# A change to a kernel

A Trainium2 kernel in raw Bass. Each change is traced through the code before it is run; then its result is given, and at the end why.

## The inputs

From the reference program:

~~~python
D_MODEL = 1024
BATCH = 1
SEQ = 256
DEPTH = 1
POOL_WINDOWS = (2, 4, 8, 16)
POOL_WIDTH = D_MODEL // 2
POOL_GROUP = POOL_WIDTH // len(POOL_WINDOWS)
HEAD_DIM = 64
N_HEADS = (D_MODEL // 2) // HEAD_DIM
N_KV_HEADS = 2
ATTN_WIDTH = N_HEADS * HEAD_DIM
KV_WIDTH = N_KV_HEADS * HEAD_DIM
WINDOW = 128
BLOCK = 128
ROPE_THETA = 500000.0
ROT_DIM = HEAD_DIM // 4
MIX_WIDTH = POOL_WIDTH + ATTN_WIDTH
IN_WIDTH = POOL_WIDTH + ATTN_WIDTH + 2 * KV_WIDTH
D_FF = 2816
EPS = 1e-6
NEG_INF = -1e30
CHUNK = 64
Q_BLOCK = 128
N_MEM = 256
SSD_HEADS = 16
SSD_HEAD_DIM = 64
SSD_D_INNER = SSD_HEADS * SSD_HEAD_DIM
SSD_GROUPS = 4
SSD_STATE = 128
SSD_CONV = 4
SSD_XBC = SSD_D_INNER + 2 * SSD_GROUPS * SSD_STATE
MLA_HEADS = 16
MLA_Q_RANK = 384
MLA_KV_RANK = 256
MLA_NOPE = 64
MLA_ROPE = 32
MLA_V = 64
ROPE_THETA_2 = 10000.0
MIX_WIDTH_2 = SSD_D_INNER + MLA_HEADS * MLA_V
IN_SSD = SSD_D_INNER + SSD_XBC + SSD_HEADS
IN_MLA = MLA_Q_RANK + MLA_KV_RANK + MLA_ROPE
MEM_HEADS = 4
def setup_inputs(seed=0):
    out = dict(first_inputs(seed))
    for name, value in second_inputs(seed + 1).items():
        if name != "x":
            out[name + "_2"] = value
    return out
def setup_inputs(seed=0):
    import zlib
    import numpy as np
    out = dict(_drawn_inputs(seed))
    spreads = {}
    factors = {'sinks': 5.391,
     'ffn2_post': 3.181,
     'norm_mix_w_2': 4.384,
     'ssd_conv_b_2': 8.0,
     'ssd_norm_w_2': 6.729,
     'mla_q_norm_w_2': 8.0,
     'mla_kv_norm_w_2': 8.0,
     'norm_memx_w_2': 8.0,
     'norm_mem_w_2': 8.0,
     'norm_ffn_w_2': 6.183,
     'ffn_conv_b_2': 26.319,
     'norm_final_w_2': 22.069,
     'ssd_d_2': 24.293}
    for name, (base, spread) in spreads.items():
        noise = np.random.default_rng([zlib.crc32(name.encode()), seed]).standard_normal(out[name].shape)
        drawn = base * np.exp(spread * noise) if base else spread * noise
        out[name] = __import__('jax').numpy.asarray(drawn.astype(out[name].dtype))
    for name, factor in factors.items():
        out[name] = (out[name] * factor).astype(out[name].dtype)
    return out
~~~

## The kernel

This version passes the check below. Parts that the changes do not touch are left out, as marked.

~~~python
from contextlib import ExitStack
import numpy as np
import concourse.bass as bass
from concourse import mybir
F32 = mybir.dt.float32
F32R = mybir.dt.float32r
BF16 = mybir.dt.bfloat16
I32 = mybir.dt.int32
ACT = mybir.ActivationFunctionType
ALU = mybir.AluOpType
AX = mybir.AxisListType
P = 128
TT = 2
S = TT * P
D = 1024
KT = D // P
DFF = 2816
EPS = 1e-6
# ... lines 19 to 23 left out
SH, SP_, SG, SN = 16, 64, 4, 128
# ... lines 25 to 33 left out
FC = 256
NCH = DFF // FC
RING = 3
UW = 2048
LAYERS = [("f0", 3 * NCH), ("win", 5), ("wout", 4), ("f1", 3 * NCH), ("in2", 15), ("qup", 3),
          ("kvup", 2), ("out_ssd", 4), ("out_mla", 4), ("mk", 4), ("mv", 4), ("mq", 4), ("mo", 4),
          ("f2", 3 * NCH)]
U0, _n = {}, 0
for _name, _k in LAYERS:
# ... lines 43 to 48 stand in the diff
NIDX = {n: i for i, (n, _) in enumerate(NORMS)}
BY_TILE = ("f0", "win", "f1", "in2", "f2")
TILE_ENDS = ("f0", "wout", "f1", "mo", "f2")
SCALE_FIRST = ("wout", "out_ssd", "mk", "mq")
GROUPS = [("swa", g, (1, 2), 4, HD) for g in range(2)] + [("mla", g, (1, 2), 4, MV) for g in range(4)] \
    + [("mem", g, (2, 2), 2, MEMD) for g in range(2)]
ROWS, _at = {}, {0: 0, 1: 0, 2: 0, 3: 0}
for _name, _tile, _k in [("mix_pre", 0, 8), ("ffn2_pre", 0, 8), ("norm_mix_w_2", 0, 8),
# ... lines 57 to 75 left out
C_ID, C_TRI, C_GT, C_BAND, C_MASK, C_FREQ = 0, 128, 256, 384, 384 + 4 * 384, 384 + 4 * 384 + 256
NFREQ = ROT1 // 2 + ROT2 // 2
C_N = C_FREQ + NFREQ
def constants():
# ... lines 80 to 85 left out
    for g, w in enumerate(POOL_WINDOWS):
        m = ((t[:, None] <= t[None, :]) & (t[:, None] > t[None, :] - w)) / np.minimum(t + 1, w)[None, :]
        m = m - np.eye(S)
        at = C_BAND + g * 384
# ... lines 90 to 93 left out
    f1 = THETA1 ** (-np.arange(0, ROT1, 2) / ROT1)
# ... lines 95 to 102 left out
def two_blocks(nc, a, consts, mla_rows, out):
    with ExitStack() as ctx:
        def sb(name, shape, dt=F32):
            return ctx.enter_context(nc.sbuf_tensor(name, shape, dt))
        def sem(name):
            return ctx.enter_context(nc.semaphore(name))
        raw = [sb(f"raw{i}", [P, UW]) for i in range(RING)]
        w_hi = [sb(f"w_hi{i}", [P, UW], F32R) for i in range(RING)]
        w_lo = [sb(f"w_lo{i}", [P, UW], F32R) for i in range(RING)]
        X = sb("X", [P, TT, D])
        xs = sb("xs", [P, TT, D])
        xT_hi = sb("xT_hi", [P, KT, S], F32R)
        xT_lo = sb("xT_lo", [P, KT, S], F32R)
        hT_hi = sb("hT_hi", [P, 2, S], F32R)
        hT_lo = sb("hT_lo", [P, 2, S], F32R)
# ... lines 118 to 129 left out
        post_ssq = sb("post_ssq", [P, TT])
        half_ssq = sb("half_ssq", [P, TT, 2])
        post_rstd = sb("post_rstd", [P, TT])
# ... lines 133 to 144 left out
        sink_exp = sb("sink_exp", [P, 2, TT, 4])
        p_sum = sb("p_sum", [P, 2, TT, 4])
        den = sb("den", [P, 2, TT, 4])
        rec = sb("rec", [P, 2, TT, 4])
# ... lines 149 to 154 stand in the diff
            if len(dims) == 2:
                return v.rearrange("p (a b) -> p a b", a=dims[0])
            if len(dims) == 3:
# ... lines 158 to 195 left out
        PROB = {"swa": (9728, 12800, 1536), "mla": (4448, 9568, 1536), "mem": (12288, 14336, 1024)}
        def prob(gi):
            at, _, n = PROB[GROUPS[gi][0]]
            return view(at + gi % 2 * n, n)
        def prob_T(gi):
            _, at, n = PROB[GROUPS[gi][0]]
            return view(at + gi % 2 * n, n)
        ps = ctx.enter_context(nc.psum_tensor("ps", [P, 8, 512], F32))
        dn = ps[:, 4:8, :].rearrange("p (t h) n -> p t (h n)", t=TT)
# ... lines 205 to 216 left out
        weights_in = [sem(f"weights_in{i}") for i in range(RING)]
        (rounded, resid, unit_used) = map(sem, ("rounded", "resid", "unit_used"))
        x_in = [sem(f"x_in{t}") for t in range(TT)]
        (small_in, pos_in, ident_in, rows_in, gain_in, mem_in, mask_rows_in, out_written) = map(sem, (
            "small_in", "pos_in", "ident_in", "rows_in", "gain_in", "mem_in", "mask_rows_in", "out_written"))
        (cols_ps, cols_ready, consts_bf, half_ready) = map(sem, ("cols_ps", "cols_ready", "consts_bf", "half_ready"))
        (ang_ready, trig_ready) = map(sem, ("ang_ready", "trig_ready"))
        (ssq_done, rstd_done, scaled, xt_ps, xt_hi, xt_lo) = map(sem, (
# ... lines 225 to 237 stand in the diff
            "rope1_done", "k_pad_done", "qT1_ps", "kT1_ps", "qT1_ready", "kT1_ready"))
        (sc_ps, negm_ready, p_ready, pT_ps, pT_ready, o_ps, o_ready) = map(sem, (
            "sc_ps", "negm_ready", "p_ready", "pT_ps", "pT_ready", "o_ps", "o_ready"))
        (in2_act, in2_dve, xbT_ps, conv_first, conv_tap, xbc_ready) = map(sem, (
            "in2_act", "in2_dve", "xbT_ps", "conv_first", "conv_tap", "xbc_ready"))
        (dt_arg, dt_exp, adt_ready, dt_ready, cum_ps, cum_exp, cb_ps, cbm_ready) = map(sem, (
            "dt_arg", "dt_exp", "adt_ready", "dt_ready", "cum_ps", "cum_exp", "cb_ps", "cbm_ready"))
        off_read, side_added = sem("off_read"), sem("side_added")
        (xs_ps, xs_tok_ready, xdt_ready, skip_ready, xd_end_ready, steps_ready, dm_ps, dm_exp, dm_masked, y_ps,
         off_ps, y_ready) = map(sem, ("xs_ps", "xs_tok_ready", "xdt_ready", "skip_ready", "xd_end_ready",
                                      "steps_ready", "dm_ps", "dm_exp", "dm_masked", "y_ps", "off_ps", "y_ready"))
        (q2_act, q2_dve, kv_ps, kv_act, kv_dve, k_rope_done, k_rope_spread, rope2_done, mT_ps, mT_act,
         mT_dve) = map(sem, ("q2_act", "q2_dve", "kv_ps", "kv_act", "kv_dve", "k_rope_done",
                             "k_rope_spread", "rope2_done", "mT_ps", "mT_act", "mT_dve"))
        (m_act, m_dve, m3_ps, m3_act, m3_dve) = map(sem, ("m_act", "m_dve", "m3_ps", "m3_act", "m3_dve"))
        (act_step, dve_step, pool_step) = map(sem, ("act_step", "dve_step", "pool_step"))
        def kt_of(name):
            parts = dict(NORMS)[name]
            return -(-sum(parts) // P) if parts else KT
        def kts(name, k=0):
# ... lines 258 to 264 stand in the diff
            return sum(TT * len(dict(NORMS)[n]) for n in REAL[:REAL.index(name) + 1])
        END = {name: U0[name] + n for name, n in LAYERS}
        TURN_BANK = {n: 4 if n in ("f0", "win", "f1", "in2", "f2") else 0 for n, _ in NORMS}
        XU = ["f0", "wout", "f1", "out_ssd", "out_mla", "mo", "f2"]
        POST = ["f0", "wout", "f1", "final"]
        POST_SCALE = {"f0": 2.0, "wout": 1.0, "f1": 2.0, "final": 1.0}
        XS_OF = {"f0": 0, "win": 1, "f1": 2, "in2": 3, "mq": 5, "f2": 6}
        def hT_n(fc):
# ... lines 273 to 278 stand in the diff
            if U0["qup"] <= u < U0["kvup"]:
                return 3 * 512
            return UW
        mem_parts = {"f0": [X], "win": [X], "f1": [X], "in2": [X], "mq": [X], "f2": [X], "mk": [xs],
                     "wout": [pool_y, o1], "out_ssd": [y_ssd[:, :, g * 256:(g + 1) * 256] for g in range(4)],
# ... lines 284 to 293 left out
        def _(sp):
            def load(k, dst_src, c=0):
                if not isinstance(c, int) or k + 3 * c >= RING:
                    sp.wait_ge(resid, 3 * c + (k - RING + 1))
                for dst, src in dst_src:
                    sp.dma_start(dst, src).then_inc(weights_in[k % RING], 16)
# ... lines 300 to 342 left out
            two_row_tiles("wout", a["w_out"][0])
# ... lines 344 to 364 left out
            two_row_tiles("mo", a["w_mem_o_2"][0])
            feed_forward("f2", a["w_ffn_up_2"][0], a["w_ffn_down_2"][0])
            for t in range(TT):
                sp.wait_ge(x_ready, 2 * len(XU) + t + 1)
                sp.dma_start(out[0].rearrange("(t p) n -> p t n", p=P)[:, t, :], xs[:, t, :]).then_inc(out_written, 16)
            sp.wait_ge(out_written, 16 * TT)
        @block.scalar
        def _(act):
# ... lines 373 to 378 left out
            act.dma_start(rows_f0[:, :], a["ffn1_pre"][0].rearrange("(r n) -> r n", n=P)).then_inc(ident_in, 16)
            def split(k, c=0):
                if isinstance(c, int) and k + 3 * c >= UNITS:
# ... lines 382 to 390 stand in the diff
                act.activation(w_hi[0][:, UW // 2:UW], raw[0][:, UW // 2:UW], ACT.Copy).then_inc(rounded, 1)
            def squares(name, tiles=range(TT)):
                parts = dict(NORMS)[name]
                if parts:
                    for i, src in enumerate(mem_parts[name]):
                        n, at = parts[i], sum(parts[:i])
                        for t in tiles:
                            if name in BY_TILE:
                                if XS_OF[name]:
                                    act.wait_ge(x_ready, 2 * XS_OF[name] - 1 + t)
                                else:
                                    act.wait_ge(x_in[t], 16)
                            elif name in XS_OF:
                                act.wait_ge(x_ready, 2 * XS_OF[name])
                            dst = xs[:, t, at:at + n]
                            if name == "mk":
                                dst = junk[:, :]
                                act.wait_ge(post_ssq_done, 4 * POST.index("f1") + 4)
# ... lines 409 to 411 left out
            def turned(name, first, n):
                parts = dict(NORMS)[name]
                for k in range(first, first + n):
                    act.wait_ge(xt_ps, kts(name, min(k // 2 * 2 + 2, kt_of(name))))
                    src = ps[:, TURN_BANK[name] + k // 2, k % 2 * S:k % 2 * S + S]
                    if parts:
                        g = col(GAIN[name]) + k
                        act.activation(xT_hi[:, k, :], src, ACT.Copy, scale=cols[:, g:g + 1]).then_inc(xt_hi, 1)
                    else:
                        act.activation(xT_hi[:, k, :], src, ACT.Copy).then_inc(xt_hi, 1)
# ... lines 422 to 424 left out
            def turned_tile(name, t):
                for k in range(KT):
                    if k % 2 == 0:
                        act.wait_ge(xt_ps, kts(name, t * KT + k + 2))
                    g = col(GAIN[name]) + k
                    act.activation(xT_hi[:, k, t * P:t * P + P], turn_at(name, t, k), ACT.Copy,
                                   scale=cols[:, g:g + 1]).then_inc(xt_hi, 1)
            def norm_by_tile(name):
                for t in range(TT):
                    turned_tile(name, t)
                    squares(name, (t,))
            def post(name):
                i = POST.index(name)
                src = X if name == "final" else dn
# ... lines 439 to 454 stand in the diff
                        continue
                    if 2 * i + t:
                        act.wait_ge(post_ssq_done, 4 * i + t)
                    act.activation(junk[:, :], src[:, t, :], ACT.Square, scale=POST_SCALE[name] * float(D) ** -0.5,
                                   accum_out=half_ssq[:, t, 0:1]).then_inc(post_ssq_done, 1)
            def rstd_is(name):
                act.wait_ge(rstd_done, REAL.index(name) + 1)
            def chunk(f, conv, k, c, peeled):
                j = c if peeled is None else 0
                fc = f * NCH + (peeled if peeled is not None else 2)
# ... lines 465 to 470 stand in the diff
                    else:
                        act.wait_ge(unit_used, 3 * j + (k + 2))
                    if conv:
                        act.activation(act_in[:, t, :], ps[:, t, :], ACT.Copy, scale=rstd[:, t, 0:1]).then_inc(u_ready, 1)
                    else:
# ... lines 476 to 482 stand in the diff
                    act.wait_ge(uT_ps, j + (n + 1))
                    act.wait_ge(taps_ready, j + (n + 1))
                    for q in range(4):
                        act.activation(conv_y[:, q, :], ps[:, 2 + q // 2, q % 2 * S:q % 2 * S + S], ACT.Identity,
                                       bias=conv_now[:, 6 + q // 2, q % 2:q % 2 + 1],
                                       scale=conv_now[:, 4 + q // 2, q % 2:q % 2 + 1]).then_inc(tap2, 1)
                    act.wait_ge(tap0, 4 * j + (4 * n + 4))
                    act.activation(silu_g[:, :, :], conv_y[:, 0:2, :], ACT.Silu).then_inc(conv_silu, 1)
                    act.wait_ge(conv_s, j + (n + 1))
                    if peeled == NCH - 1:
                        act.wait_ge(unit_used, k + 3)
                    act.activation(hT_hi[:, :, :], act_s[:, :, :], ACT.Copy).then_inc(hT_hi_done, 1)
                elif peeled == NCH - 1:
                    for t in range(TT):
                        act.wait_ge(end_hT_ps, TT * f + t + 1)
                        act.activation(hT_half(hT_hi, t), hT_half(ps[:, 2, :].rearrange("p (q n) -> p q n", q=2), t),
                                       ACT.Copy).then_inc(end_hT_hi, 1)
                else:
                    act.wait_ge(hT_ps, j + (hT_n(fc) + 1))
                    act.activation(hT_hi[:, :, :].rearrange("p a b -> p (a b)"), ps[:, 2, :],
                                   ACT.Copy).then_inc(hT_hi_done, 1)
            def feed_forward(f, conv):
                name = f"f{f}"
                u = U0[name]
                if f == 0:
                    act.wait_ge(cols_ps, 1)
                    act.activation(cols[:, COL_F0:COL_F0 + KT], ps[:, 3, 0:KT], ACT.Copy).then_inc(cols_ready, 1)
                    act.wait_ge(cols_ready, 1)
                if f == 0:
                    turned_tile(name, 0)
                    split_first()
                    squares(name, (0,))
                    split(1)
                    turned_tile(name, 1)
                    squares(name, (1,))
                else:
                    norm_by_tile(name)
# ... lines 520 to 535 stand in the diff
            def exps(gi):
                kind, g, nk, hg, dv = GROUPS[gi]
                scale = {"swa": HD ** -0.5, "mla": QK ** -0.5, "mem": MEMD ** -0.5}[kind]
                at = 0
# ... lines 540 to 802 left out
        def _(dve):
# ... lines 804 to 808 left out
            TTn = nc.vector.tensor_tensor
            STT = nc.vector.scalar_tensor_tensor
            def scale_rows(dst, src, factor):
                return nc.vector.tensor_scalar(dst, src, factor, None, ALU.mult)
            def split(k, c=0):
                if isinstance(c, int) and k + 3 * c >= UNITS:
# ... lines 815 to 821 stand in the diff
                TTn(w_lo[0][:, 0:UW // 2], raw[0][:, 0:UW // 2], w_hi[0][:, 0:UW // 2].bitcast(F32),
                    ALU.subtract).then_inc(first_resid, 1)
                dve.wait_ge(rounded, 1)
                TTn(w_lo[0][:, UW // 2:UW], raw[0][:, UW // 2:UW], w_hi[0][:, UW // 2:UW].bitcast(F32),
                    ALU.subtract).then_inc(resid, 1)
            def rstd_is(name):
                dve.wait_ge(rstd_done, REAL.index(name) + 1)
            def scaled_input(name):
                parts = dict(NORMS)[name]
                if name in SCALE_FIRST:
                    rstd_is(name)
                    at = 0
# ... lines 834 to 839 left out
            def turned(name, first, n):
                parts = dict(NORMS)[name]
                for k in range(first, first + n):
                    dve.wait_ge(xt_hi, kts(name, min(k // 2 * 2 + 2, kt_of(name))))
                    src = ps[:, TURN_BANK[name] + k // 2, k % 2 * S:k % 2 * S + S]
                    hi = xT_hi[:, k, :].bitcast(F32)
                    if parts:
                        g = col(GAIN[name]) + k
                        STT(out=xT_lo[:, k, :], in0=src, scalar=cols[:, g:g + 1], in1=hi, op0=ALU.mult,
                            op1=ALU.subtract).then_inc(xt_lo, 1)
                    else:
                        TTn(xT_lo[:, k, :], src, hi, ALU.subtract).then_inc(xt_lo, 1)
# ... lines 852 to 854 left out
            def turned_tile(name, t, first=0, n=KT):
                for k in range(first, first + n):
                    if k % 2 == 0:
                        dve.wait_ge(xt_hi, kts(name, t * KT + k + 2))
# ... lines 859 to 908 stand in the diff
                        STT(out=act_s[:, t, :], in0=ps[:, t, FC:2 * FC], scalar=rstd[:, t, 0:1], in1=silu_g[:, t, :],
# ... lines 910 to 916 stand in the diff
                    for tap, first_done in ((1, tap2), (0, tap1)):
                        back = 2 - tap
                        for q in range(4):
                            dve.wait_ge(first_done, 4 * j + (4 * n + (q // 2 * 2 + 1 if tap == 1 else q) + 1))
                            src = ps[:, 2 + q // 2, q % 2 * S:q % 2 * S + S]
                            STT(out=conv_y[:, q, back:S], in0=src[:, 0:S - back],
                                scalar=conv_now[:, 2 * tap + q // 2, q % 2:q % 2 + 1], in1=conv_y[:, q, back:S],
                                op0=ALU.mult, op1=ALU.add).then_inc(tap1 if tap == 1 else tap0, 1)
                    dve.wait_ge(conv_silu, j + (n + 1))
                    TTn(act_s[:, :, :], silu_g[:, :, :], conv_y[:, 2:4, :], ALU.mult).then_inc(conv_s, 1)
                    dve.wait_ge(hT_hi_done, j + (hT_n(fc) + 1))
                    TTn(hT_lo[:, :, :], act_s[:, :, :], hT_hi[:, :, :].bitcast(F32), ALU.subtract).then_inc(hT_lo_done, 1)
                elif peeled == NCH - 1:
                    for t in range(TT):
                        dve.wait_ge(end_hT_hi, TT * f + t + 1)
                        TTn(hT_half(hT_lo, t), hT_half(ps[:, 2, :].rearrange("p (q n) -> p q n", q=2), t),
                            hT_half(hT_hi, t).bitcast(F32), ALU.subtract).then_inc(end_hT_lo, 1)
                else:
                    dve.wait_ge(hT_hi_done, j + (hT_n(fc) + 1))
                    TTn(hT_lo[:, :, :].rearrange("p a b -> p (a b)"), ps[:, 2, :],
                        hT_hi[:, :, :].rearrange("p a b -> p (a b)").bitcast(F32), ALU.subtract).then_inc(hT_lo_done, 1)
# ... lines 938 to 968 left out
            def feed_forward(f, conv):
                name = f"f{f}"
                u = U0[name]
                if f == 0:
                    dve.wait_ge(cols_ready, 1)
                    turned_tile(name, 0)
                    split_first()
                    split(1)
# ... lines 977 to 991 stand in the diff
            def row_max(gi):
                kind, g, nk, hg, dv = GROUPS[gi]
                scale = {"swa": HD ** -0.5, "mla": QK ** -0.5, "mem": MEMD ** -0.5}[kind]
                at, b = 0, gi % 2
                for t in range(TT):
                    n = nk[t] * P
                    dve.wait_ge(sc_ps, 2 * gi + t + 1)
                    link(nc.vector.tensor_reduce(mx[:, t, 0:hg], banks(0, 3)[:, at:at + hg * n].rearrange(
                        "p (h n) -> p h n", h=hg), AX.X, ALU.max))
                    if kind == "swa":
# ... lines 1002 to 1004 left out
                        TTn(sink_arg[:, b, t, :], sinks, neg_max[:, b, t, :], ALU.add).then_inc(negm_ready, 1)
# ... lines 1006 to 1237 left out
            add_tile("mo", 0)
            add_tile("mo", 1)
# ... lines 1240 to 1244 left out
            for t in range(TT):
                dve.wait_ge(post_ssq_done, 4 * POST.index("final") + t + 1)
                nc.vector.tensor_scalar(post_ssq[:, t:t + 1], half_ssq[:, t, 0:1], EPS * POST_SCALE["final"] ** 2, None,
                                        ALU.add).then_inc(post_sum_done, 1)
            dve.wait_ge(gain_in, 64)
            for t in range(TT):
                dve.wait_ge(post_rstd_done, 2 * POST.index("final") + t + 1)
                STT(out=xs[:, t, :], in0=X[:, t, :], scalar=post_rstd[:, t:t + 1], in1=gain_row[:, :],
                    op0=ALU.mult, op1=ALU.mult).then_inc(x_ready, 1)
        @block.tensor
        def _(pe):
            def product(out_, lhs, rhs, first, last, **kw):
                (lh, ll), (rh, rl) = lhs, rhs
                pe.matmul(out_, lh, rh, start=first, stop=False, **kw)
                pe.matmul(out_, lh, rl, start=False, stop=False, **kw)
                return pe.matmul(out_, ll, rh, start=False, stop=last, **kw)
# ... lines 1261 to 1267 stand in the diff
                src = {"out_mla": o2, "mo": o3, "mla": tail[:, :, T_Q:T_Q + QR + KVR]}.get(name, xs if name in SCALE_FIRST else X)
                for t in range(TT):
                    if name in XS_OF and src is X:
                        if XS_OF[name]:
                            pe.wait_ge(x_ready, 2 * XS_OF[name] - (1 - t if name != "f2" else 0))
                        else:
                            pe.wait_ge(x_in[t], 16)
                    for k in range(first, first + (n or kt_of(name))):
                        ins = pe.transpose(ps[:, TURN_BANK[name] + k // 2, k % 2 * S + t * P:k % 2 * S + t * P + P],
                                           src[:, t, k * P:k * P + P], ident)
                        if t == 1:
                            ins.then_inc(xt_ps, 1)
            def xT_there(name, k):
# ... lines 1281 to 1295 stand in the diff
                    for half in range(2):
                        if t == 0 and half == 0:
                            turn_tile(name, 0)
                        if t == 0 and half == 1:
                            turn_tile(name, 1)
                        for r in range(4):
                            if k == 0 and half == 0 and t == 0 and r < 2:
                                pe.wait_ge(first_resid, 1)
                            elif t == 0:
                                pe.wait_ge(resid, k + half + 1)
                            pe.wait_ge(xt_lo, kts(name, t * KT + 4 * half + r + 1))
                            last = product(ps[:, t, :], xT(4 * half + r, t), wt(k + half, 512 * r, 512),
                                           half == 0 and r == 0, half == 1 and r == 3)
                        if t == 1:
                            last.then_inc(unit_used, 1)
                        elif half == 1 and done0 is not None:
                            last.then_inc(done0, 1)
            def by_rows(name, i):
                k = U0[name] + i
                pe.wait_ge(resid, k + 1)
                for r in range(2):
# ... lines 1317 to 1327 stand in the diff
                        for h in range(2):
                            last = product(dn[:, t, 512 * h:512 * h + 512], xT(2 * i + r, t),
                                           wt(k, 1024 * r + 512 * h, 512), i == 0 and r == 0, i == 3 and r == 1)
                last.then_inc(unit_used, 1)
# ... lines 1332 to 1334 left out
            def turned_result(name):
                for i in range(4):
                    k = U0[name] + i
                    pe.wait_ge(resid, k + 1)
# ... lines 1339 to 1348 left out
            def chunk(k, b, n=512):
                for half in range(2):
                    pe.wait_ge(resid, k + half + 1)
                    for t in range(TT):
                        for r in range(4):
                            last = product(ps[:, b + t, 0:n], xT(4 * half + r, t), wt(k + half, n * r, n),
                                           half == 0 and r == 0, half == 1 and r == 3)
                    last.then_inc(unit_used, 1)
            def narrow(k, b, nk, at, n, stride, end=True):
                pe.wait_ge(resid, k + 1)
# ... lines 1359 to 1362 left out
            def gate_up(k, j, between=None):
                for half in range(2):
                    pe.wait_ge(resid, 3 * j + (k + half + 1))
                    for t in range(TT):
                        if between is not None and half == 0 and t == 1:
                            between()
                        for r in range(4):
                            last = product(ps[:, t, :], xT(4 * half + r, t), wt(k + half, 512 * r, 512),
                                           half == 0 and r == 0, half == 1 and r == 3)
# ... lines 1372 to 1394 stand in the diff
                if t:
                    pe.wait_ge(end_hT_lo, TT * f + 1)
                for q in range(2):
                    last = pe.transpose(ps[:, 2, q * S + t * P:q * S + t * P + P], act_s[:, t, q * P:q * P + P], ident)
                last.then_inc(end_hT_ps, 1)
            def turn(f, conv, j, c):
                if conv:
# ... lines 1402 to 1407 left out
                else:
                    for t in range(TT):
                        pe.wait_ge(s_ready, 2 * j + (2 * (f * NCH + c) + t + 1))
# ... lines 1411 to 1414 left out
            def small_columns():
                pe.wait_ge(rows_in, 16 * (len(ROWS) + 3))
                for i, n in enumerate(ROW_TILES):
                    last = pe.transpose(ps[:, 3, COL_AT[i]:COL_AT[i] + n], rows[0:n, i, :], ident_n(n))
                last.then_inc(cols_ps, 1)
            def feed_forward(f, conv):
                name = f"f{f}"
                u = U0[name]
                n_hT = hT_n(f * NCH)
                first_chunk(name, u, gu_ps)
                if conv:
                    turn(f, conv, 0, 0)
                    gate_up(u + 2, 0)
                else:
                    pe.wait_ge(s_ready, 2 * f * NCH + 1)
# ... lines 1430 to 1441 stand in the diff
                    pe.wait_ge(hT_lo_done, n_hT + NCH - 1)
                    turn(f, conv, 0, NCH - 1)
                    down(k9, 0, n_hT + NCH - 1, False)
# ... lines 1445 to 1460 stand in the diff
                    pe.wait_ge(p_ready, 2 * gi)
                at = 0
                for t in range(TT):
                    n = nk[t] * P
                    keys = slice(0, n)
                    if kind == "swa":
                        per = 512 // n
                        for b in range(hg // per):
                            out_ = banks(0, 3)[:, at + 512 * b:at + 512 * b + 512].rearrange("p (h n) -> p h n", h=per)
# ... lines 1470 to 1547 left out
            for g in range(4):
                at = C_BAND + 384 * g
# ... lines 1550 to 1632 left out
            for i in range(2 * SG):
# ... lines 1634 to 1639 left out
                for h in range(4):
                    at = (4 * g + h) * SP_
# ... lines 1642 to 1723 left out
def kernel(**inputs):
# ... lines 1725 to 1733 left out
    for name, v in zip(("shape_constants", "mla_mask_rows"), constants()):
        arrays[name] = v
        fixed.append(nc.dram_tensor(name, v.shape, F32, kind="ExternalInput").ap())
# ... lines 1737 to 1740 left out
~~~

## The check

Each version is built for the chip and then run in the instruction-level simulator with its race detector on. The run must end, and the outputs must be finite and agree with the reference within bounds. A version can fail by a data race, a semaphore race, a deadlock, NaN or inf, wrong values, a read of memory that it has not written, or a refusal by the build. The simulator fills memory that was never written with NaN and refuses most reads of bytes that still belong to an earlier tile.

## Change 1, to the kernel above

~~~diff
--- before.py
+++ after.py
@@ -43,6 +43,12 @@
     U0[_name] = _n
     _n += _k
 UNITS = _n
+SPARE = {}
+for _name in ("f0", "wout", "f1", "mo"):
+    _end = U0[_name] + dict(LAYERS)[_name]
+    SPARE[_end - 2], SPARE[_end - 1] = RING, RING + 1
+HOME = {u: SPARE.get(u, (u - sum(v < u for v in SPARE)) % RING) for u in range(UNITS)}
+HOME_BEFORE = {u: max((v for v in range(u) if HOME[v] == HOME[u]), default=None) for u in range(UNITS)}
 NORMS = [("f0", (1024,)), ("win", (1024,)), ("wout", (512, 512)), ("f1", (1024,)), ("in2", (1024,)),
          ("mla", (QR, KVR)), ("out_ssd", (256,) * 4), ("out_mla", None), ("mk", (1024,)),
          ("mq", (1024,)), ("mo", None), ("f2", (1024,))]
@@ -149,6 +155,11 @@
         conv_now = sb("conv_now", [P, 8, 2])
         k_rope = sb("k_rope", [P, TT, ROPE])
         sm = sb("sm", [P, 12, TT * SH])
+        with ExitStack() as under_arena:
+            under_arena.enter_context(nc.sbuf_tensor("below_spare", [P, 10592], F32))
+            for i in range(2):
+                w_hi.append(under_arena.enter_context(nc.sbuf_tensor(f"spare_hi{i}", [P, UW], F32R)))
+                w_lo.append(under_arena.enter_context(nc.sbuf_tensor(f"spare_lo{i}", [P, UW], F32R)))
         arena = sb("arena", [P, 18784])
         def view(at, *dims):
             v = arena[:, at:at + int(np.prod(dims))]
@@ -225,13 +236,13 @@
             "ssq_done", "rstd_done", "scaled", "xt_ps", "xt_hi", "xt_lo"))
         (gu_ps, silu_done, s_ready, hT_ps, hT_hi_done, hT_lo_done) = map(sem, (
             "gu_ps", "silu_done", "s_ready", "hT_ps", "hT_hi_done", "hT_lo_done"))
-        (end_hT_ps, end_hT_hi, end_hT_lo, tile0_done) = map(sem, (
-            "end_hT_ps", "end_hT_hi", "end_hT_lo", "tile0_done"))
+        (end_hT_ps, end_hT_hi, end_hT_lo, half_done) = map(sem, (
+            "end_hT_ps", "end_hT_hi", "end_hT_lo", "half_done"))
         (first_rounded, first_resid) = map(sem, ("first_rounded", "first_resid"))
         (u_ready, uT_ps, taps_ready, tap2, tap1, tap0, conv_silu, conv_s) = map(sem, (
             "u_ready", "uT_ps", "taps_ready", "tap2", "tap1", "tap0", "conv_silu", "conv_s"))
-        (post_ssq_done, post_sum_done, post_rstd_done, post_t, x_ready) = map(sem, (
-            "post_ssq_done", "post_sum_done", "post_rstd_done", "post_t", "x_ready"))
+        (post_ssq_done, post_sum_done, post_rstd_done, post_t, x_half, x_ready) = map(sem, (
+            "post_ssq_done", "post_sum_done", "post_rstd_done", "post_t", "x_half", "x_ready"))
         (z1_act, z1_dve, dT_ps, dT_ready, pool_ps, pool_ready) = map(sem, (
             "z1_act", "z1_dve", "dT_ps", "dT_ready", "pool_ps", "pool_ready"))
         (rope1_done, k_pad_done, qT1_ps, kT1_ps, qT1_ready, kT1_ready) = map(sem, (
@@ -258,7 +269,7 @@
             i = NIDX[name]
             return sum(kt_of(n) * (TT if n in BY_TILE else 1) for n, _ in NORMS[:i]) + k
         def turn_at(name, t, k):
-            b = (4 + 2 * t, 5 + 2 * t, 2, 3)[k // 2]
+            b = (4 + 2 * t, 2, 5 + 2 * t, 3)[k // 2]
             return ps[:, b, k % 2 * P:k % 2 * P + P]
         REAL = [n for n, p in NORMS if p]
         def parts_done(name):
@@ -273,6 +284,11 @@
             return fc - min(fc // NCH, 2)
         def hT_half(tile, t):
             return tile[:, :, t * P:t * P + P]
+        def half_is_done(engine, name, t, h):
+            if t and h:
+                engine.wait_ge(unit_used, END[name])
+            else:
+                engine.wait_ge(half_done, 3 * TILE_ENDS.index(name) + 2 * t + h + 1)
         def width(u):
             if u == U0["in2"] + 10:
                 return 8 * (IN2 - 3584)
@@ -382,9 +398,9 @@
                     return
                 n = width(k) if isinstance(c, int) else UW
                 act.wait_ge(weights_in[k % RING], 32 * c + 32 * (k // RING + 1))
-                if not isinstance(c, int) or k + 3 * c >= RING:
-                    act.wait_ge(unit_used, 3 * c + (k - RING + 1))
-                act.activation(w_hi[k % RING][:, 0:n], raw[k % RING][:, 0:n], ACT.Copy).then_inc(rounded, 1)
+                if HOME_BEFORE[k] is not None:
+                    act.wait_ge(unit_used, 3 * c + (HOME_BEFORE[k] + 1))
+                act.activation(w_hi[HOME[k]][:, 0:n], raw[k % RING][:, 0:n], ACT.Copy).then_inc(rounded, 1)
             def split_first():
                 act.wait_ge(weights_in[0], 32)
                 act.activation(w_hi[0][:, 0:UW // 2], raw[0][:, 0:UW // 2], ACT.Copy).then_inc(first_rounded, 1)
@@ -439,16 +455,11 @@
                 for t in range(TT):
                     if name == "final":
                         act.wait_ge(x_ready, 2 * len(XU) - 1 + t)
-                    elif t == 0:
-                        act.wait_ge(tile0_done, TILE_ENDS.index(name) + 1)
-                    else:
-                        act.wait_ge(unit_used, END[name])
                     if name != "final":
                         for h in range(2):
+                            half_is_done(act, name, t, h)
                             if 4 * i + 2 * t + h:
                                 act.wait_ge(post_ssq_done, 4 * i + 2 * t + h)
-                            if h:
-                                act.wait_ge(post_t, 2 * (2 * i + t) + 1)
                             act.activation(junk[:, 512 * h:512 * h + 512], ps[:, 4 + 2 * t + h, :], ACT.Square,
                                            scale=POST_SCALE[name] * float(D) ** -0.5,
                                            accum_out=half_ssq[:, t, h:h + 1]).then_inc(post_ssq_done, 1)
@@ -465,6 +476,8 @@
                 split(k + 2, j)
                 if peeled != 0 or conv:
                     split(k + 3, j)
+                if peeled == NCH - 1:
+                    split(k + 4)
                 for t in range(TT):
                     if t == 0:
                         act.wait_ge(gu_ps, j + (fc + 1))
@@ -476,7 +489,9 @@
                         act.activation(silu_g[:, t, :], ps[:, t, 0:FC], ACT.Silu, scale=rstd[:, t, 0:1]).then_inc(silu_done, 1)
                 if peeled == 0 and not conv:
                     split(k + 3, j)
-                if peeled != 0:
+                if peeled == NCH - 1:
+                    split(k + 5)
+                elif peeled != 0:
                     split(k + 4, j)
                 if conv:
                     n = fc - 2 * NCH
@@ -520,16 +535,15 @@
                 rstd_is(name)
                 chunk(f, conv, u, 0, 0)
                 chunk(f, conv, u + 2, 0, 1)
+                with act.Fori(0, NCH - 3) as j:
+                    chunk(f, conv, u + 5, j, None)
                 if f == 0:
                     act.wait_ge(cols_ps, 2)
                     act.activation(cols[:, 0:NCOLS], ps[:, 3, 0:NCOLS], ACT.Copy).then_inc(cols_ready, 1)
                     act.wait_ge(ang_ready, 1)
                     act.activation(trig[:, :, :, :], ang[:, :, :, :], ACT.Sin).then_inc(trig_ready, 1)
                     act.wait_ge(cols_ready, 2)
-                with act.Fori(0, NCH - 3) as j:
-                    chunk(f, conv, u + 5, j, None)
                 chunk(f, conv, u + 3 * NCH - 4, 0, NCH - 1)
-                split(u + 3 * NCH + 1)
             def dense(name, units):
                 for i in range(units):
                     split(U0[name] + i + 2)
@@ -815,7 +829,7 @@
                     return
                 n = width(k) if isinstance(c, int) else UW
                 dve.wait_ge(rounded, 3 * c + (k + 1))
-                TTn(w_lo[k % RING][:, 0:n], raw[k % RING][:, 0:n], w_hi[k % RING][:, 0:n].bitcast(F32),
+                TTn(w_lo[HOME[k]][:, 0:n], raw[k % RING][:, 0:n], w_hi[HOME[k]][:, 0:n].bitcast(F32),
                     ALU.subtract).then_inc(resid, 1)
             def split_first():
                 dve.wait_ge(first_rounded, 1)
@@ -859,50 +873,50 @@
                     g = col(GAIN[name]) + k
                     STT(out=xT_lo[:, k, t * P:t * P + P], in0=turn_at(name, t, k), scalar=cols[:, g:g + 1],
                         in1=xT_hi[:, k, t * P:t * P + P].bitcast(F32), op0=ALU.mult, op1=ALU.subtract).then_inc(xt_lo, 1)
-            def tile_done(name, t):
-                if t == 0:
-                    dve.wait_ge(tile0_done, TILE_ENDS.index(name) + 1)
-                else:
-                    dve.wait_ge(unit_used, END[name])
             def times_gain(name, t):
                 i = POST.index(name)
-                tile_done(name, t)
-                for h in (1, 0):
+                for h in range(2):
+                    n = 4 * i + 2 * t + h + 1
+                    dve.wait_ge(post_ssq_done, n)
+                    if h:
+                        STT(out=post_ssq[:, t:t + 1], in0=half_ssq[:, t, 0:1], scalar=EPS * POST_SCALE[name] ** 2,
+                            in1=half_ssq[:, t, 1:2], op0=ALU.add, op1=ALU.add).then_inc(post_sum_done, 1)
                     c = slice(512 * h, 512 * h + 512)
-                    if h == 0:
-                        dve.wait_ge(post_ssq_done, 4 * i + 2 * t + 1)
                     TTn(xs[:, t, c], ps[:, 4 + 2 * t + h, :], gain_row[:, c], ALU.mult).then_inc(post_t, 1)
-                dve.wait_ge(post_ssq_done, 4 * i + 2 * t + 2)
-                STT(out=post_ssq[:, t:t + 1], in0=half_ssq[:, t, 0:1], scalar=EPS * POST_SCALE[name] ** 2,
-                    in1=half_ssq[:, t, 1:2], op0=ALU.add, op1=ALU.add).then_inc(post_sum_done, 1)
             def into_x(name, t):
                 i = POST.index(name)
                 dve.wait_ge(post_t, 4 * i + 2 * t + 2)
                 dve.wait_ge(post_rstd_done, 2 * i + t + 1)
-                STT(out=X[:, t, :], in0=xs[:, t, :], scalar=post_rstd[:, t:t + 1], in1=X[:, t, :], op0=ALU.mult,
-                    op1=ALU.add).then_inc(x_ready, 1)
+                for h in range(2):
+                    c = slice(512 * h, 512 * h + 512)
+                    STT(out=X[:, t, c], in0=xs[:, t, c], scalar=post_rstd[:, t:t + 1], in1=X[:, t, c], op0=ALU.mult,
+                        op1=ALU.add).then_inc(x_ready if h else x_half, 1)
             def post_and_norm(name, after):
                 dve.wait_ge(gain_in, 16 * (POST.index(name) + 1))
                 times_gain(name, 0)
                 into_x(name, 0)
+                turned_tile(after, 0, 0, 4)
                 times_gain(name, 1)
-                turned_tile(after, 0, 0, 4)
+                turned_tile(after, 0, 4, 4)
                 into_x(name, 1)
-                turned_tile(after, 0, 4, 4)
                 turned_tile(after, 1)
             def add_to_x(name):
                 dve.wait_ge(unit_used, END[name])
                 for t in range(TT):
                     TTn(X[:, t, :], dn[:, t, :], X[:, t, :], ALU.add).then_inc(x_ready, 1)
             def add_tile(name, t):
-                tile_done(name, t)
-                TTn(X[:, t, :], dn[:, t, :], X[:, t, :], ALU.add).then_inc(x_ready, 1)
+                for h in range(2):
+                    half_is_done(dve, name, t, h)
+                    c = slice(512 * h, 512 * h + 512)
+                    TTn(X[:, t, c], dn[:, t, c], X[:, t, c], ALU.add).then_inc(x_ready if h else x_half, 1)
             def chunk(f, conv, k, c, peeled):
                 j = c if peeled is None else 0
                 fc = f * NCH + (peeled if peeled is not None else 2)
                 split(k + 2, j)
                 if peeled != 0 or conv:
                     split(k + 3, j)
+                if peeled == NCH - 1:
+                    split(k + 4)
                 if not conv:
                     for t in range(TT):
                         dve.wait_ge(silu_done, 2 * j + (2 * fc + t + 1))
@@ -910,7 +924,9 @@
                             op0=ALU.mult, op1=ALU.mult).then_inc(s_ready, 1)
                 if peeled == 0 and not conv:
                     split(k + 3, j)
-                if peeled != 0:
+                if peeled == NCH - 1:
+                    split(k + 5)
+                elif peeled != 0:
                     split(k + 4, j)
                 if conv:
                     n = fc - 2 * NCH
@@ -977,15 +993,13 @@
                     turned_tile(name, 1)
                 rstd_is(name)
                 chunk(f, conv, u, 0, 0)
+                chunk(f, conv, u + 2, 0, 1)
+                with dve.Fori(0, NCH - 3) as j:
+                    chunk(f, conv, u + 5, j, None)
                 if f == 0:
                     angles()
-                chunk(f, conv, u + 2, 0, 1)
-                if f == 0:
                     dve.wait_ge(cols_ready, 2)
-                with dve.Fori(0, NCH - 3) as j:
-                    chunk(f, conv, u + 5, j, None)
                 chunk(f, conv, u + 3 * NCH - 4, 0, NCH - 1)
-                split(u + 3 * NCH + 1)
             def dense(name, units):
                 for i in range(units):
                     split(U0[name] + i + 2)
@@ -1261,7 +1275,7 @@
             def xT(k, t):
                 return xT_hi[:, k, t * P:t * P + P], xT_lo[:, k, t * P:t * P + P]
             def wt(k, at, n):
-                return w_hi[k % RING][:, at:at + n], w_lo[k % RING][:, at:at + n]
+                return w_hi[HOME[k]][:, at:at + n], w_lo[HOME[k]][:, at:at + n]
             def norm(name, first=0, n=None):
                 if name in SCALE_FIRST and first == 0:
                     pe.wait_ge(scaled, SCALE_FIRST.index(name) + 1)
@@ -1281,15 +1295,17 @@
                 if name in NIDX:
                     pe.wait_ge(xt_lo, kts(name, k + 1))
             def turn_tile(name, t):
-                if XS_OF[name]:
-                    pe.wait_ge(x_ready, 2 * XS_OF[name] - 1 + t)
-                else:
-                    pe.wait_ge(x_in[t], 16)
                 for k in range(KT):
+                    if k == 0 and not XS_OF[name]:
+                        pe.wait_ge(x_in[t], 16)
+                    elif k == 0:
+                        pe.wait_ge(x_half, 2 * BY_TILE.index(name) - 1 + t)
+                    elif k == 4 and XS_OF[name]:
+                        pe.wait_ge(x_ready, 2 * XS_OF[name] - 1 + t)
                     if name == "f0" and t == 0 and k == 4:
                         pe.wait_ge(cols_ready, 1)
-                    if t == 1 and k == 4:
-                        pe.wait_ge(xt_lo, kts(name, KT))
+                    if t == 1 and k in (2, 6):
+                        pe.wait_ge(xt_lo, kts(name, k + 2))
                     pe.transpose(turn_at(name, t, k), X[:, t, k * P:k * P + P], ident).then_inc(xt_ps, 1)
             def first_chunk(name, k, done0=None):
                 for t in range(TT):
@@ -1317,11 +1333,11 @@
                     xT_there(name, 2 * i + r)
                 if name in TILE_ENDS and i == 3:
                     for t in range(TT):
-                        for r in range(2):
-                            for h in range(2):
+                        for h in range(2):
+                            for r in range(2):
                                 last = product(dn[:, t, 512 * h:512 * h + 512], xT(2 * i + r, t),
                                                wt(k, 1024 * r + 512 * h, 512), False, r == 1)
-                        last.then_inc(unit_used if t else tile0_done, 1)
+                            last.then_inc(unit_used if t and h else half_done, 1)
                     return
                 for r in range(2):
                     for t in range(TT):
@@ -1372,23 +1388,27 @@
                         if half == 1 and t == 0:
                             last.then_inc(gu_ps, 1)
                     last.then_inc(unit_used, 1)
-            def down_part(k, r, t, first, final):
+            def down_part(k, r, t, first):
                 for h in range(2):
                     last = product(dn[:, t, 512 * h:512 * h + 512],
                                    (hT_hi[:, r, t * P:t * P + P], hT_lo[:, r, t * P:t * P + P]),
-                                   wt(k, 1024 * r + 512 * h, 512), first and r == 0, final and r == 1)
+                                   wt(k, 1024 * r + 512 * h, 512), first and r == 0, False)
                 return last
+            def down_half(k, r, t, h):
+                return product(dn[:, t, 512 * h:512 * h + 512],
+                               (hT_hi[:, r, t * P:t * P + P], hT_lo[:, r, t * P:t * P + P]),
+                               wt(k, 1024 * r + 512 * h, 512), False, r == 1)
             def down(k, j, n_hT, first):
                 pe.wait_ge(hT_lo_done, j + n_hT)
                 pe.wait_ge(resid, 3 * j + (k + 1))
                 for r in range(2):
                     for t in range(TT):
-                        last = down_part(k, r, t, first, False)
+                        last = down_part(k, r, t, first)
                 last.then_inc(unit_used, 1)
-            def down_tile(k, t, final):
+            def down_tile(k, t):
                 pe.wait_ge(resid, k + 1)
                 for r in range(2):
-                    last = down_part(k, r, t, False, final)
+                    last = down_part(k, r, t, False)
                 return last
             def end_turn(f, t):
                 pe.wait_ge(s_ready, 2 * (f * NCH + NCH - 1) + t + 1)
@@ -1430,12 +1450,12 @@
                     gate_up(u + 2, 0, lambda: turn(f, conv, 0, 0))
                 down(u + 4, 0, n_hT + 1, True)
                 turn(f, conv, 0, 1)
-                if f == 0:
-                    small_columns()
                 with pe.Fori(0, NCH - 3) as j:
                     gate_up(u + 5, j)
                     down(u + 7, j, n_hT + 2, False)
                     turn(f, conv, j, 2)
+                if f == 0:
+                    small_columns()
                 gate_up(u + 3 * NCH - 4, 0)
                 k9, k10 = u + 3 * NCH - 2, u + 3 * NCH - 1
                 if conv:
@@ -1445,16 +1465,19 @@
                     pe.wait_ge(hT_lo_done, n_hT + NCH)
                 else:
                     pe.wait_ge(hT_lo_done, n_hT + NCH - 1)
-                    down_tile(k9, 0, False)
+                    down_tile(k9, 0)
                     end_turn(f, 0)
-                    last = down_tile(k9, 1, False)
+                    last = down_tile(k9, 1)
                     last.then_inc(unit_used, 1)
                     end_turn(f, 1)
                 for t in range(TT):
                     if not conv:
                         pe.wait_ge(end_hT_lo, TT * f + t + 1)
-                    last = down_tile(k10, t, True)
-                    last.then_inc(unit_used if t else tile0_done, 1)
+                    pe.wait_ge(resid, k10 + 1)
+                    for h in range(2):
+                        for r in range(2):
+                            last = down_half(k10, r, t, h)
+                        last.then_inc(unit_used if t and h else half_done, 1)
             def scores(gi):
                 kind, g, nk, hg, dv = GROUPS[gi]
                 if gi and GROUPS[gi - 1][0] == kind:
~~~

### Trace

**Step 1, the hunks.**
- `SPARE`, `HOME`, `HOME_BEFORE`: the last two units of f0, wout, f1 and mo go to weight slots 3 and 4; other units are renumbered modulo 3.
- `under_arena`: five tensors take addresses that `arena` reuses.
- Semaphores: `tile0_done` goes, `half_done` and `x_half` come.
- `turn_at`: bank order becomes 4+2t, 2, 5+2t, 3.
- `half_is_done`: a new wait helper.
- ACT and DVE `split`, and `wt`: slots come from `HOME`, and the reuse wait from `HOME_BEFORE`.
- ACT `post`: per-half waits; the `post_t` wait goes.
- `chunk`: two next-layer splits move earlier, one of them into the last chunk.
- f0: columns and angles move behind the loop.
- DVE `times_gain`, `into_x`, `post_and_norm`, `add_tile`: per half.
- PE `turn_tile`, `by_rows`, `down_half`: half-wise waits and increments.

**Step 2, slots in f0.** NCH = 11, so f0 is units 0..32 and `SPARE` is {31: 3, 32: 4}. `w_hi` has three entries plus two appended, so indices 3 and 4 exist. The loop runs j = 0..7 and splits 7, 8, 9 plus 3j. At j = 0 the homes are 1, 2, 0 with predecessors 4, 5, 6; at j = 4 units 19, 20, 21 repeat those homes; at j = 7 units 28, 29, 30 do as well. No spare falls inside the loop, so a static `HOME[k]` with `3*c` is right. PE reads 5, 6, 7 + 3j by the same table.

**Step 3, after the spares.** Unit 33 has home (33-2)%3 = 1; slot 1 last held unit 28, and the wait is `unit_used` ≥ 29. Unit 34 goes to slot 2, after 29, wait ≥ 30. Unit 35 goes to slot 0, after 30. Unit 42 (f1): (42-4)%3 = 2, predecessor 37; 43 follows 38; 44 follows 39. In f1 unit 49 follows 46, so its loop is periodic too. f2 has all eight spares before it and none inside. DVE's lo write waits on `rounded`, hence behind ACT's wait. `raw` stays on `k % RING` with the load's `resid` wait.

**Step 4, can the earlier splits block?** In f0's last chunk k = 29. ACT splits 31 and 32 (no slot wait), then 33 needing `unit_used` ≥ 29, which is `down` of unit 28 in trip j = 7. That needs `hT_lo_done` ≥ 9, chunk 8's, finished by both engines in trip j = 6. Unit 34 needs unit 29 used; it sits after the silu whose t = 1 wait already asked for `k + 2` = 31. DVE keeps the order 31, 32, 33, products, 34. In f2, k+4 and k+5 reach `UNITS` and return before `HOME` is read. No cycle.

**Step 5, overlay of the arena.** 10592 + 4·2048 = 18784 words, exactly the arena, so no growth. Spares lie at arena words 10592 upward, overlapping swa probabilities (9728..12800) and transposes (12800..15872), and mem's 12288..16384. `HOME_BEFORE[40]` = 31 orders nothing against attention, so is unit 40 written over a live tile? `dense` makes all four splits in one sequence. In the passing version unit U0+3's split waited for unit U0 to be used, whose product needs ACT's `turned`. At least the start of `turned` must thus precede it on ACT, and `xt_ps` comes only from PE transposes of inputs derived from the finished attention outputs. PE is in order, so its reads of `prob_T` lie behind that point. The same argument holds for mo. One gap: that places `turned` ahead of unit U0+3 strictly, and of unit U0+2 only if `dense` is not preceded by extra splits or interleaved in its hidden callers. Whether `pool_y`, `o1` or `o3` lie above word 10592 is also in left-out lines. In f0 and f1 the question is whether something in that range is loaded early and used later; those views are unseen too. Nothing printed shows a clash.

**Step 6, half semaphores.** PE order is (t0,h0), (t0,h1), (t1,h0) on `half_done`, then `unit_used` for (t1,h1). `half_is_done` asks 3·index+1, +2, +3, then `END`. `TILE_ENDS` matches execution order. Each half's six matmuls are complete before its increment, since h is now outside r and both accumulate with start False in their own bank.

**Step 7, PSUM conflicts in `post`.** ACT squares bank 4+2t+h after its half; DVE multiplies that bank only after `post_ssq_done` ≥ 4i+2t+h+1. Thus the removed `post_t` wait, which guarded the old 1-then-0 order, has no work left. PE is meanwhile in another bank. The sum STT sits in h = 1, after both accumulators.

**Step 8, cycle in `post_and_norm`?** DVE now does `turned_tile(after, 0, 0, 4)` before `times_gain(name, 1)`, and needs ACT's `turned_tile`. ACT must leave `post` first: its t = 1 squares wait only on PE and its own counts, and the printed `post` computes no reciprocal root. The producer of `post_rstd` is unseen, but not in this function. PE's tile-0 transposes need only `x_half` and `x_ready` of tile 0. Tile 1 needs `into_x(name, 1)`, behind tile-0 lo values whose transposes PE can already supply. It resolves.

**Step 9, `x_half` and bank reuse.** Producers: f0, wout, f1, mo and f2, two each. `2*BY_TILE.index(name) - 1 + t` gives win 1, 2; f1 3, 4; in2 5, 6; f2 7, 8, while `out_ssd` and `out_mla` raise only `x_ready`. For f2, x_half 7 frees bank 4 (k 0, 1), k 2, 3 use bank 2, and k = 4 waits `x_ready` 11, which frees bank 5. Tile 1 at k = 2 overwrites bank 2 after `xt_lo` 4, and at k = 6 bank 3 after `xt_lo` 8; both tile-0 readers are finished. f0's columns in bank 3 are guarded by the `cols_ready` wait at k = 4, ahead of k = 6.

**Step 10, X and xs.** `x_ready` fires on the second half. The Trainium skill states VectorE's queue is strict FIFO, so the first half is behind it; ACT's squares may then overwrite xs. `into_x` waits on `post_t` and `post_rstd_done`, so no bare read-after-write on the engine.

**Step 11, moved columns.** PE issues `small_columns` after the loop, and it waits only on DMA; ACT then waits `cols_ps` 2 and `ang_ready`, and DVE produces the angles before waiting `cols_ready` 2. Non-conv turns use bank 2, so bank 3 is free.

**Step 12, weighing.** No printed line gives a fault. The riskiest new access is ACT writing the spare slots over the arena in wout and mo. It is held back by `act.wait_ge(xt_ps, ...)` in `turned`, with its callers unseen. If anything fails, a data race there comes first. The forecast is a pass.

Verdict before the run: it passes the check (chance of passing: 77 in 100).

### Result

The version passed the check. It also gave the right result on a Trainium2 chip.

## Why change 1 passed

A near version failed with a data race:

~~~text
PsumBankConflict: PSUM bank conflict (core 0): DVE READ(ps) and the earlier PE WRITE(ps) both use PSUM bank 5, partitions 0-31, and nothing orders them: the earlier instruction is PE instruction #3889 and engine DVE is only synchronized with PE instructions through #3873.
Prior Instruction I-6059 :  PE Matmult out=[dt.float32@ps_set+2688:[[4096, 128], [1, 128]]] in=[dt.float32@cst_set:[[2200, 128], [1, 128]], dt.float32@X_set+384:[[2048, 128], [1, 128]]] start_tensor_calc=True stop_tensor_calc=True is_transpose=True tile_size=(128, 128) tile_position=(0, 0)  update:S[xt_ps]++1
[cut]
~~~

From that version to this one:

~~~diff
--- before.py
+++ after.py
@@ -270,5 +270,5 @@
             return sum(kt_of(n) * (TT if n in BY_TILE else 1) for n, _ in NORMS[:i]) + k
         def turn_at(name, t, k):
-            b = (4 + 2 * t, 5 + 2 * t, 2, 3)[k // 2]
+            b = (4 + 2 * t, 2, 5 + 2 * t, 3)[k // 2]
             return ps[:, b, k % 2 * P:k % 2 * P + P]
         REAL = [n for n, p in NORMS if p]
@@ -1305,6 +1305,6 @@
                     if name == "f0" and t == 0 and k == 4:
                         pe.wait_ge(cols_ready, 1)
-                    if t == 1 and k == 4:
-                        pe.wait_ge(xt_lo, kts(name, KT))
+                    if t == 1 and k in (2, 6):
+                        pe.wait_ge(xt_lo, kts(name, k + 2))
                     pe.transpose(turn_at(name, t, k), X[:, t, k * P:k * P + P], ident).then_inc(xt_ps, 1)
             def first_chunk(name, k, done0=None):
~~~

The place where it could most easily have broken is the mo-to-f2 handover in PSUM. `add_tile` now raises `x_half` after reading bank 4, while its second half still has to read `dn[:, t, c]` in bank 5. For tile 0, PE starts f2's transposes at `x_half` 7.

In the near version k = 2 and 3 went to `5 + 2 * t`, bank 5, with no further wait. The message fits: offset 2688 is 5·512 + 128, and `X_set+384` is tile 0, k = 3. The DVE read is not named, but the counts fit `add_tile("mo", 0)` with h = 1: its `half_done` wait covers PE through mo's (t0, h1), and the sixteen PE instructions #3874 to #3889 are then the twelve matmuls of tile 1 and the transposes k = 0 to 3.

Here `(4 + 2 * t, 2, 5 + 2 * t, 3)` sends k = 2 and 3 to bank 2. Bank 5 is first written at k = 4, behind `pe.wait_ge(x_ready, 2 * XS_OF[name] - 1 + t)`, which is 11 and is raised by that second add. Tile 1 reuses banks 2 and 3 at k = 2 and 6, so the waits are `xt_lo` counts 4 and 8. The posted layers were less exposed: `into_x` waits for both `post_t` before `x_half`.

The deciding rule is the Trainium skill's PSUM page: two engines must be kept apart per bank and quadrant, whatever the columns. Here the columns overlap as well: k = 3 writes columns 128 to 255 of bank 5, and the second add reads the whole bank. The near version on a chip: not run.

The trace in hindsight. The forecast was right, and step 9 decided it: `x_half` 7 frees bank 4, k = 2 and 3 use bank 2, and k = 4 waits for `x_ready` 11, which frees bank 5. Those counts hold on recount. 

Step 12 ranked the spare weight slots as the riskiest access, but the near run shows that the bank order was the narrower place. Step 5 rested on left-out lines: the callers of `turned` and the places of `pool_y`, `o1` and `o3` in the arena. Step 8 left the writer of `post_rstd` unseen. The simulator pass settles these doubts for the checker, and the correct chip run shows no harm there.

To carry over. When a handover is split into halves, list for each half-signal which PSUM banks its producer has still to read, and check that the consumer's bank order enters those banks only after the later signal; if the order moves, recheck the reuse wait of every bank shared between tiles.
